# A change to a kernel

A Trainium2 kernel in raw Bass. Each change is traced through the code before it is run; then its result is given, and at the end why.

## The inputs

From the reference program:

~~~python
D_MODEL = 2048
BATCH = 1
SEQ = 512
DEPTH = 1
N_META = 16
CHUNK = 64
META_PAD = CHUNK - N_META
MLSTM_HEADS = 8
QK_HEAD_DIM = D_MODEL // 16
V_HEAD_DIM = D_MODEL // 8
D_QK = MLSTM_HEADS * QK_HEAD_DIM
D_V = MLSTM_HEADS * V_HEAD_DIM
D_CONV = D_MODEL
CONV_WIDTH = 31
PEER_HEADS = 8
PEER_KEYS = 128
PEER_EXPERTS = PEER_KEYS * PEER_KEYS
PEER_TOPK = 16
PEER_QDIM = 256
PEER_HALF = PEER_QDIM // 2
PEER_BLOCK = 128
FORGET_BIAS = 3.0
LOG_ZERO_GATE = -1.0e4
EPS = 1e-6
SEG_SIZES = (D_QK, D_QK, D_V, D_V, MLSTM_HEADS, MLSTM_HEADS, MLSTM_HEADS, MLSTM_HEADS, 2 * D_CONV, 2 * D_MODEL)
SPLIT_POINTS = tuple(sum(SEG_SIZES[:i + 1]) for i in range(len(SEG_SIZES) - 1))
D_IN_TOTAL = sum(SEG_SIZES)
kernel_name = 'hybrid_mlstm_conformer_peer_encoder'
_drawn_inputs = setup_inputs
def setup_inputs(seed: int = 0) -> dict:
    key = jax.random.key(seed)
    ks = jax.random.split(key, 20)
    def nrm(kk, shape, scale):
        return jax.random.normal(kk, shape, jnp.float32) * scale
    f_f0 = SPLIT_POINTS[4]
    f_b0 = SPLIT_POINTS[6]
    b_in = nrm(ks[4], (DEPTH, D_IN_TOTAL), 0.02)
    b_in = b_in.at[:, f_f0:f_f0 + MLSTM_HEADS].add(FORGET_BIAS).at[:, f_b0:f_b0 + MLSTM_HEADS].add(FORGET_BIAS)
    return {
        'x': nrm(ks[0], (BATCH, SEQ, D_MODEL), 1.0),
        'meta_tokens': nrm(ks[1], (N_META, D_MODEL), 1.0),
        'norm1_w': 1.0 + nrm(ks[2], (DEPTH, D_MODEL), 0.02),
        'w_in': nrm(ks[3], (DEPTH, D_MODEL, D_IN_TOTAL), D_MODEL ** -0.5),
        'b_in': b_in,
        'mlstm_norm_w': 1.0 + nrm(ks[5], (DEPTH, D_V), 0.02),
        'w_mlstm_out': nrm(ks[6], (DEPTH, D_V, D_MODEL), D_V ** -0.5),
        'conv_w': nrm(ks[7], (DEPTH, CONV_WIDTH, D_CONV), CONV_WIDTH ** -0.5),
        'conv_b': nrm(ks[8], (DEPTH, D_CONV), 0.02),
        'conv_ln_w': 1.0 + nrm(ks[9], (DEPTH, D_CONV), 0.02),
        'conv_ln_b': nrm(ks[10], (DEPTH, D_CONV), 0.02),
        'w_conv_out': nrm(ks[11], (DEPTH, D_CONV, D_MODEL), D_CONV ** -0.5),
        'b_conv_out': nrm(ks[12], (DEPTH, D_MODEL), 0.02),
        'w_o': nrm(ks[13], (DEPTH, D_MODEL, D_MODEL), D_MODEL ** -0.5),
        'norm2_w': 1.0 + nrm(ks[14], (DEPTH, D_MODEL), 0.02),
        'peer_w_q': nrm(ks[15], (DEPTH, D_MODEL, PEER_HEADS * PEER_QDIM), D_MODEL ** -0.5),
        'peer_sub_keys': nrm(ks[16], (DEPTH, 2, PEER_KEYS, PEER_HALF), PEER_HALF ** -0.5),
        'peer_u': nrm(ks[17], (DEPTH, PEER_EXPERTS, D_MODEL), D_MODEL ** -0.5),
        'peer_v': nrm(ks[18], (DEPTH, PEER_EXPERTS, D_MODEL), 0.5),
        'final_norm_w': 1.0 + nrm(ks[19], (D_MODEL,), 0.02),
    }
def setup_inputs(seed=0):
    import zlib
    import numpy as np
    out = dict(_drawn_inputs(seed))
    spreads = {}
    factors = {}
    for name, (base, spread) in spreads.items():
        noise = np.random.default_rng([zlib.crc32(name.encode()), seed]).standard_normal(out[name].shape)
        drawn = base * np.exp(spread * noise) if base else spread * noise
        out[name] = jnp.asarray(drawn.astype(out[name].dtype))
    for name, factor in factors.items():
        out[name] = (out[name] * factor).astype(out[name].dtype)
    return out
~~~

## The kernel

This version passes the check below. Parts that the changes do not touch are left out, as marked.

~~~python
from contextlib import ExitStack
import numpy as np
import concourse.bass as bass
from concourse import mybir
F32 = mybir.dt.float32
F32R = mybir.dt.float32r
U32 = mybir.dt.uint32
ALU = mybir.AluOpType
ACT = mybir.ActivationFunctionType
AX = mybir.AxisListType
ds = bass.ds
P = 128
D = 2048
KT = D // P
NM = 16
T = 512
L = T + NM
HALF = L // 2
# ... lines 19 to 21 left out
KEYS = 128
# ... lines 23 to 28 left out
A1, A2 = 0, NB_A1
B1 = A2 + NB_A2
# ... lines 31 to 37 left out
GJ = 8
# ... lines 39 to 42 left out
QD = P // 32
U_A1, U_A2, U_B2, U_C1 = 0, 38, 99, 114
U_A1_X, U_A2_X, U_B2_X, U_C1_X = 6, 52, B2 + 4, C1 + 4
# ... lines 46 to 53 left out
def encoder_block(nc, xT, w_proj, w_gate, b_gate, w_mo, w_co, w_o, w_q, u_blocks, v_blocks, cols,
                  bias_proj, conv_w, sub_keys, out):
    rows_dram = nc.dram_tensor("rows_scratch", (NH, 4, T), F32, kind="Internal").ap()
    ga_dram = nc.dram_tensor("gate_a_scratch", (KT, P, T), F32, kind="Internal").ap()
    gb_dram = nc.dram_tensor("gate_b_scratch", (KT, P, T), F32, kind="Internal").ap()
    h_dram = nc.dram_tensor("h_scratch", (P, KT * T), F32, kind="Internal").ap()
    z_dram = nc.dram_tensor("z_scratch", (NB_E, P, NT), F32, kind="Internal").ap()
    g_dram = nc.dram_tensor("g_scratch", (NT // CH, P, KEYS * CH), F32, kind="Internal").ap()
    v_rows = nc.dram_tensor("v_rows", (KEYS // GJ, P, GJ, GJ, 256), F32, kind="Internal").ap()
    u_rows = nc.dram_tensor("u_rows", (KEYS, QD, 32, QD, KT * 32), F32, kind="Internal").ap()
    at = [(nc.sbuf_base + 31) // 32 * 32]
    def place(name, shape, dt, offset=None):
        size = 4 * int(np.prod(shape[1:]))
        where = at[0] if offset is None else offset
        t = nc.alloc_sbuf_tensor_at(name, shape, dt, offset=where)
        if offset is None:
            at[0] += (size + 31) // 32 * 32
        return t
    xh_at = at[0]
    XH = place("x_hi", [P, KT, L], F32R)
    xl_at = at[0]
    XL = place("x_lo", [P, KT, L], F32R)
    raw_at = at[0]
    RAW = [place(f"w_raw{s}", [P, D], F32) for s in range(2)]
    WH = [place(f"w_hi{s}", [P, D], F32R) for s in range(2)]
    WL = [place(f"w_lo{s}", [P, D], F32R) for s in range(2)]
    col = place("columns", [P, 9, KT], F32)
    N1W, N2W, FNW, MNW, CB, LNW, LNB, BCO, EPSC = range(9)
    bias = place("bias_proj", [P, NB_A1 + NB_A2], F32)
    nbias = place("neg_bias_o", [P, NB_A1], F32)
    cw_at = at[0]
    cw = place("conv_w", [P, KT * CW], F32)
    sk_at = at[0]
    sk = place("sub_keys", [P, 2, KEYS], F32)
    ones = place("ones", [P, P], F32)
    ident = place("ident", [P, P], F32)
    iota = place("iota", [P, P], F32)
    cT = place("c_cols", [P, 2, TT, NH], F32)
    cM = place("c_meta", [NM, NH], F32)
    warm = place("table_warm_up", [P, 1], F32)
    rcol = place("rstd_column", [P, 1], F32)
    r1 = at[0]
    R1 = place("r1", [P, KT, L], F32)
    r2 = at[0]
    R2 = place("r2", [P, KT, T], F32)
    dd = at[0]
    assert nc.sbuf_usable_end - dd >= 35000, nc.sbuf_usable_end - dd
    def lay(start, items):
        made, where = [], start
        for name, shape, dt in items:
            made.append(place(name, shape, dt, where))
            where += (4 * int(np.prod(shape[1:])) + 31) // 32 * 32
        return made, where
    (sq0, sq1, sq2, sq3, rb1, wg, bg, gsb), e = lay(dd, [("sq0", [P, L], F32), ("sq1", [P, L], F32),
                                          ("sq2", [P, L], F32), ("sq3", [P, L], F32), ("rb1", [P, L], F32),
                                          ("w_gate", [P, KT, 32], F32), ("b_gate", [32, 1], F32), ("gate_rows", [32, L], F32)])
    (gi, gf, gt, gF, gM, gz), e2 = lay(r2, [(n, [NH, 2, L], F32) for n in ("log_i", "f_pre", "g_tmp", "cum_f", "cum_max")]
                                  + [("g_zero", [NH, L], F32)])
    assert e2 <= dd
# ... lines 113 to 139 stand in the diff
        ("s_rest", [P, TT, KEYS], F32), ("cand", [P, TT, 256], F32), ("cand_rest", [P, TT, 256], F32),
        ("top_v", [P, TT, PH, TOPK], F32), ("top_pos", [P, TT, PH, TOPK], U32), ("top_a", [P, TT, PH * TOPK], F32),
        ("top_b", [P, TT, PH * TOPK], F32), ("sv0", [P, TT, TOPK], F32), ("sv1", [P, TT, TOPK], F32),
        ("si0", [P, TT, TOPK], U32), ("si1", [P, TT, TOPK], U32), ("cand_v", [P, TT, TOPK], F32),
        ("cand_pos", [P, TT, TOPK], U32), ("pos_bits", [P, TT, PH, TOPK], U32)])
    assert e8 <= dd, (e8, dd)
    (EQ, GA, EI), e9 = lay(dd + 2 * row, [("eq", [P, P * TOPK], F32), ("ga", [P, TT, PH * TOPK], F32), ("ei", [P, TT, P], F32)])
    assert e9 <= dd + 8 * row
    (ixu, ixs, ixf, ixz), e9 = lay(dd + 2 * row, [("ix_j", [P, P], U32), ("ix_group", [P, P], U32), ("ix_row", [P, P], F32),
        ("ix_z", [P, P], F32)])
    (VI, ZI, GS), e9 = lay(cw_at, [("v_index", [P, P], U32), ("z_index", [P, P], U32), ("gate_pairs", [P, P], F32)])
    assert e9 <= sk_at
    ZP = place("z_pairs", [P, P], F32, sk_at)
    (EJ, smx), e9 = lay(dd + 9 * row, [("ej", [P, TT, P], F32), ("smx", [P, TT * PH], F32)])
    zs, e10 = lay(dd, [(f"z_stage{u}", [P, NT], F32) for u in range(2)])
    (IT, JT, AT), e10 = lay(dd + 2 * row, [(n, [P, NT], F32) for n in ("i_t", "j_t", "a_t")])
    assert e10 <= dd + 8 * row
    hot, e11 = lay(dd + 9 * row, [(f"{n}{s}", [P, 4, P], F32) for s in range(2) for n in ("hot_i", "hot_j")])
    hot_i, hot_j = hot[0::2], hot[1::2]
    (GB0, UG0, XR), e12 = lay(r1, [("g_chunk0", [P, KEYS * CH], F32), ("u_row0", [P, D], F32), ("x_rows", [P, QD, KT, 32], F32)])
    assert e12 <= r2
    (GB1, UG1, UG2), e12 = lay(r2, [("g_chunk1", [P, KEYS * CH], F32), ("u_row1", [P, D], F32), ("u_row2", [P, D], F32)])
    assert e12 <= dd
    GB, UG = [GB0, GB1], [UG0, UG1, UG2]
    (GG0, GG1, VG0), e13 = lay(r1, [(f"g_group{s}", [P, NT // CH, GJ * CH], F32) for s in range(2)] + [("v_row0", [P, D], F32)])
    assert e13 <= r2
    HG = place("h_rows", [P, KT, P], F32, r1 + 8 * GJ * NT)
    (OUT, ACC), e13 = lay(r2, [("out_sums", [P, KT, NT], F32), ("v_sums", [P, D], F32)])
    assert e13 <= dd
    (XHO, VG1), e13 = lay(xh_at, [("x_hi_o", [P, KT, NT], F32R), ("v_row1", [P, D], F32)])
    assert e13 <= xl_at
    (XLO, VG2), e13 = lay(xl_at, [("x_lo_o", [P, KT, NT], F32R), ("v_row2", [P, D], F32)])
    assert e13 <= raw_at
    (ZG1,), e14 = lay(dd + 2 * row, [("z_group1", [P, GJ, NT], F32)])
    assert e14 <= dd + 8 * row
    (ZG0,), e14 = lay(dd + 9 * row, [("z_group0", [P, GJ, NT], F32)])
    GG, ZG, VG = [GG0, GG1], [ZG0, ZG1], [VG0, VG1, VG2]
    for end in (e, e4, e5, e6, e7, e9, e11, e14):
        assert end <= nc.sbuf_usable_end, (end - dd, nc.sbuf_usable_end - dd)
    with ExitStack() as ctx:
        bk = [ctx.enter_context(nc.psum_tensor(f"bank{i}", [P, 512], F32)) for i in range(8)]
        A = bk[3:]
        o_bank = [[bk[0], A[0]], [bk[2], bk[1]]]
        x_banks = [bk[2], A[0], A[3], A[4]]
        def sem(name):
            return ctx.enter_context(nc.semaphore(name))
# ... lines 186 to 202 left out
        sq_zero = sem("square_sum_zero")
# ... lines 204 to 228 left out
        st_out = sem("gates_stored")
# ... lines 230 to 249 left out
        gg_first = [sem("g_group_first0"), sem("g_group_first1")]
        zg_first = [sem("z_group_first0"), sem("z_group_first1")]
        act_rdy = sem("act_ready")
# ... lines 253 to 259 stand in the diff
        ug_dot = sem("u_row_dotted")
        zp_act = sem("z_pairs_act")
        vg_ld = [sem(f"v_row_loaded{s}") for s in range(VSLOT)]
# ... lines 263 to 284 left out
        def r1tile(k):
            return r1f[:, k * T:k * T + T] if isinstance(k, int) else r1f[:, ds(k * T, T)]
        @block.sync
        def _(sp):
            def stream(src, nblocks, b0, first=0):
                with sp.Fori(0, (nblocks - first) // 2) as i:
                    for u in range(2):
                        sp.wait_ge(w_lo, b0 + first + u + 1 + 2 * i)
                        sp.dma_start(RAW[u][:, :], src[ds(2 * i + first + u, 1), :, :].rearrange("o p n -> (o p) n")
# ... lines 294 to 303 left out
            def row_copy(n):
                jg, d = n // GJ, n % GJ
                src = v_blocks[n, :, :].rearrange("i (j c) -> i j c", j=GJ)
                sp.dma_start(v_rows[jg, :, :, d, :], src).then_inc(vr_st, 16)
            def weights(src, n, b0):
# ... lines 309 to 370 stand in the diff
                    sp.dma_start(RAW[u][:, :], u_blocks[ds(n + u, 1), :, :].rearrange("o p n -> (o p) n")
                                 ).then_inc(w_loaded[u], 16)
            with sp.Fori(0, (Z_LOOK + 4) // 2) as i:
# ... lines 374 to 393 left out
            def out_blocks(gg, par, more):
                for r in range(8):
# ... lines 396 to 399 left out
                    if more and r == 3:
# ... lines 401 to 413 left out
            sp.wait_ge(st_out, 16 * 2 * KT)
# ... lines 415 to 418 left out
        def _(pool):
# ... lines 420 to 427 left out
            for r, dst in enumerate((gi[:, 0, :], gf[:, 0, :], gi[:, 1, :], gf[:, 1, :])):
# ... lines 429 to 431 left out
            for r, (t, d) in enumerate(((gM, 0), (gt, 0), (gM, 1), (gt, 1))):
                pool.dma_start(rows_dram[:, r, :], t[:, d, NM:L]).then_inc(r_st, 16)
# ... lines 434 to 436 left out
            def head_side(h):
                pool.wait_ge(pv_use, 4 * h)
                pool.dma_start(rows[:, :, :].rearrange("p a t -> p (a t)"),
                               rows_dram[ds(h, 1), :, :].rearrange("h a t -> h (a t)").to_broadcast((P, 4 * T))
                               ).then_inc(r_ld, 16)
            def square_sum(n):
                pool.wait_ge(hq_rdy, 2 * n)
                pool.sem_inc(turns[1], 1)
                pool.tensor_tensor(hs_sq[:, 0, :], hs_sq[:, 0, :], hs_sq[:, 1, :], ALU.add).then_inc(hp_rdy, 1)
# ... lines 446 to 455 left out
            def tile_sums(h):
# ... lines 457 to 461 left out
                pool.tensor_copy(SF[:, 0:P], fw(0)[:, 0:P]).then_inc(ps_rdy, 1)
                pool.tensor_tensor(SF[:, P:T], fw(0)[:, P:T], fw(1), ALU.add).then_inc(ps_rdy, 1)
                pool.tensor_copy(SB[:, 3 * P:T], PB[:, B_OFF[3] + 3 * P:B_OFF[3] + T]).then_inc(ps_rdy, 1)
                pool.tensor_tensor(SB[:, 0:3 * P], bw(3, 3 * P), bw(2, 3 * P), ALU.add).then_inc(ps_rdy, 1)
                for n in range(1, 3):
                    pool.wait_ge(ps_rdy, 9 * h + 2 * n + 2)
                    pool.sem_inc(turns[1], 1)
                    pool.tensor_tensor(SF[:, P * (n + 1):T], SF[:, P * (n + 1):T], fw(n + 1), ALU.add).then_inc(ps_rdy, 1)
                    w = P * (3 - n)
                    pool.tensor_tensor(SB[:, 0:w], SB[:, 0:w], bw(2 - n, w), ALU.add).then_inc(ps_rdy, 1)
                pool.wait_ge(ps_rdy, 9 * h + 8)
                pool.sem_inc(turns[1], 1)
                pool.tensor_tensor(SF[0:NM, :], SF[0:NM, :], PM[:, :], ALU.add).then_inc(ps_rdy, 1)
# ... lines 475 to 477 left out
            with pool.Fori(1, NH) as h:
                head_side(h)
                square_sum(h)
                masks(h)
                tile_sums(h)
# ... lines 483 to 491 stand in the diff
            def mean_part(c):
                pool.wait_ge(cv_done, c + 1)
                pool.wait_ge(mean_add, c + 1)
                pool.sem_inc(turns[1], 1)
                pool.tensor_tensor(msum[:, :], msum[:, :], r1tile(c), ALU.add).then_inc(mean_add, 1)
            def square_part(n, k, s, spread=0):
# ... lines 498 to 500 left out
                pool.tensor_tensor(ssum[:, :], ssum[:, :], SQ[s][:, :], ALU.add).then_inc(ss_use, 1)
# ... lines 502 to 505 left out
            pool.wait_ge(st_out, 32 * KT)
            def side_load(src, e0, n, u):
                pool.wait_ge(evac_v, n + (e0 - 1))
                if src is not None:
                    part = src[ds(n, 1), :, :].rearrange("o p t -> (o p) t")
                else:
                    part = xT[:, ds(n, 1), NM:L].rearrange("p o t -> p (o t)")
                pool.dma_start(side[u][:, :], part).then_inc(side_ld[u], 16)
            pool.wait_ge(ur_turn, U_B2)
            for n in range(3):
                side_load(ga_dram, 56, n, n % 2)
# ... lines 517 to 522 stand in the diff
                    side_load(ga_dram, 56, 6, 0)
                square_part(KT, k, k % 4)
            side_load(ga_dram, 56, 7, 1)
            with pool.Fori(4, KT // 2) as i:
                for u in range(2):
                    side_load(ga_dram, 56, 2 * i + u, u)
            pool.wait_ge(ss_spread, 1)
            pool.memset(ssum[:, :], 0.0).then_inc(sq_zero, 1)
            with pool.Fori(0, KT // 2) as i:
                for u in range(2):
                    side_load(gb_dram, 72, 2 * i + u, u)
            for u in range(2):
                side_load(None, 88, u, u)
            pool.wait_ge(sq_zero, 2)
# ... lines 537 to 564 left out
            for b in range(QD):
                pool.wait_ge(ur_st[b], 16 * KEYS)
# ... lines 567 to 595 left out
            pool.memset(ssum[:, :], 0.0).then_inc(sq_zero, 1)
            for q in range(4):
                pool.wait_ge(tq_rdy, q + 1)
                pool.sem_inc(turns[1], 1)
                if q == 0:
                    pool.tensor_copy(msum[:, :], SQ[0][:, :]).then_inc(tq_sum, 1)
                else:
                    pool.wait_ge(tq_sum, q)
                    pool.tensor_tensor(msum[:, :], msum[:, :], SQ[q][:, :], ALU.add).then_inc(tq_sum, 1)
            pool.wait_ge(sq_zero, 3)
            for k in range(KT - 2):
# ... lines 607 to 609 left out
                pool.tensor_tensor(ssum[:, 0:NT], ssum[:, 0:NT], SQ[k % 4][:, 0:NT], ALU.add).then_inc(ss_use, 1)
# ... lines 611 to 615 left out
        def _(pe):
# ... lines 617 to 620 left out
            def blk(b, s, outs, waits, x0=None, free=False):
                pe.wait_ge(w_lo, b + 3)
                for k, (bank, c0, n) in enumerate(outs):
                    for ws, wv in waits[k]:
                        pe.wait_ge(ws, wv)
                    for kt in range(KT):
                        if x0 is not None and k == 0 and kt % 4 == 0:
                            pe.wait_ge(x_lo, x0 + kt + 4)
                        wcol = slice(kt * P, kt * P + P)
                        m = mm3(bank[:, 0:n], WH[s][:, wcol], WL[s][:, wcol], XH[:, kt, c0:c0 + n], XL[:, kt, c0:c0 + n],
# ... lines 631 to 647 left out
            for kt in range(KT):
                pe.wait_ge(u_rdy, kt + 1)
                pe.matmul(A[2][0:32, 0:HALF], wg[:, kt, :], R1[:, kt, 0:HALF], start=kt == 0, stop=kt == KT - 1)
                m = pe.matmul(A[3][0:32, 0:HALF], wg[:, kt, :], R1[:, kt, HALF:L], start=kt == 0, stop=kt == KT - 1)
# ... lines 652 to 655 left out
                m = mm3(bk[0][:, :], WH[0][:, wcol], WL[0][:, wcol], XH[:, kt, NM:L], XL[:, kt, NM:L], kt == 0, kt == KT - 1)
# ... lines 657 to 664 left out
            def head_sum(n):
                pe.wait_ge(hp_rdy, n)
                pe.wait_ge(ab_rdy, 2 * n)
                pe.matmul(A[2][:, :], ones[:], hs_sq[:, 0, :], start=True, stop=True).then_inc(hs_rdy, 1)
            def head(h, first):
                b = 6 * h
                if not first:
                    blk(b, 0, TOKS(bk[0]), [[(evac_a, 6 * h)]])
                blk(b + 1, 1, FULL(bk[1], bk[2]), [[], []])
                if not first:
                    head_sum(h)
                blk(b + 2, 0, FULL(bk[0], bk[1]), [[(evac_v, 3 * h + 1)], [(evac_v, 3 * h + 2)]])
                if first:
# ... lines 678 to 683 left out
                if first:
                    pe.wait_ge(c_ev, 2)
                pe.matmul(A[4][0:NM, :], kT[:, 0:NM], qT[:, :], start=True, stop=True).then_inc(s_rdy, 1)
                blk(b + 3, 1, FULL(bk[2], bk[0]), [[(evac_v, 3 * h + 3)], [(evac_a, 6 * h + 1)]])
                blk(b + 4, 0, TOKS(bk[1]), [[(evac_a, 6 * h + 2)]])
# ... lines 689 to 697 left out
                blk(b + 5, 1, TOKS(bk[2]), [[(evac_a, 6 * h + 3)]])
                pe.wait_ge(vt_ev, 3 * h + 3)
                pe.wait_ge(ps_rdy, 9 * h + 9)
                pe.matmul(A[2][:, :], ones[:], SF[:, :], start=True, stop=True).then_inc(pv_rdy, 1)
# ... lines 702 to 708 left out
                pe.matmul(A[2][:, :], ones[:], SB[:, :], start=True, stop=True).then_inc(pv_rdy, 1)
# ... lines 710 to 718 left out
            def channel(c, first=False, last=False):
                b = A2 + 4 * c
                blk(b, 0, FULL(bk[0], bk[1]), [[(evac_v, 24 + 2 * c)], [(evac_a, 48 + 4 * c - 1)]])
# ... lines 722 to 739 left out
            pe.matmul(A[0][:, :], ones[:], msum[:, :], start=True, stop=True).then_inc(ln_m, 1)
# ... lines 741 to 744 left out
            pe.matmul(A[1][:, :], ones[:], ssum[:, :], start=True, stop=True).then_inc(ss_spread, 1)
# ... lines 746 to 778 left out
            def zone(n, u, free=False):
                blk(Z1 + n, u, [(bk[u], 0, NT)], [[(z_out, n - 1)]], free=free)
            blk(Z1, 0, [(bk[0], 0, NT)], [[(evac_v, 119)]])
            scores(15, 1)
            blk(Z1 + 1, 1, [(bk[1], 0, NT)], [[(evac_v, 120)]])
# ... lines 784 to 787 left out
            for q, bank in enumerate(x_banks):
                for k in range(4):
                    m = pe.transpose(bank[:, P * k:P * k + P], r1f[:, (4 * q + k) * T + NT:(4 * q + k) * T + T], ident[:])
# ... lines 791 to 797 left out
            for k, src in enumerate((EI, EJ, GA)):
# ... lines 799 to 836 left out
            with pe.Fori(0, KEYS // GJ // 2 - 1) as gg:
# ... lines 838 to 840 left out
            pe.wait_ge(x_lo, 80 + KEYS)
            for r in range(8):
# ... lines 843 to 849 left out
                if r == 4:
                    pe.wait_ge(at_add, 4)
                    pe.wait_ge(tq_sum, 4)
                    for c in range(4):
                        m = pe.matmul(A[4][:, 0:P], ones[:], msum[:, P * c:P * c + P], start=c == 0, stop=c == 3)
                    m.then_inc(ts_rdy, 1)
            pe.wait_ge(ss_use, 4 * KT - 3)
            pe.matmul(A[1][:, 0:NT], ones[:], ssum[:, 0:NT], start=True, stop=False)
# ... lines 858 to 862 left out
        def _(act):
# ... lines 864 to 878 left out
            act.activation(rb1[:, 0:HALF], A[0][:, 0:HALF], ACT.Sqrt, bias=col[:, EPSC, 0:1], scale=1.0 / D).then_inc(rt_rdy, 1)
            act.activation(rb1[:, HALF:L], A[1][:, 0:HALF], ACT.Sqrt, bias=col[:, EPSC, 0:1], scale=1.0 / D).then_inc(rt_rdy, 1)
# ... lines 881 to 892 left out
            def floors():
                act.wait_ge(gv, 7)
                for d in range(2):
                    act.activation(gt[:, d, NM:L], gt[:, d, NM:L], ACT.Exp, scale=-1.0).then_inc(ga_step, 1)
            def head_squares(n):
                for v in range(2):
                    act.wait_ge(h_rdy, 2 * n + v - 1)
                    act.activation(hs_sq[:, v, :], hh[:, v, :], ACT.Square).then_inc(hq_rdy, 1)
            def head_root(n):
                act.wait_ge(hs_rdy, n)
                act.activation(rs_h[:, :], A[2][:, :], ACT.Sqrt, bias=col[:, EPSC, 0:1], scale=1.0 / 256).then_inc(hr_rdy, 1)
            def head(h, first):
# ... lines 905 to 909 left out
                if first:
# ... lines 911 to 915 left out
                if first:
# ... lines 917 to 926 left out
                if first:
                    take_v(0, (bk[0], bk[1]))
# ... lines 929 to 932 left out
                if not first:
                    take_v(0, (bk[0], bk[1]))
                take_v(1, (bk[2], bk[0]))
# ... lines 936 to 938 left out
                act.activation(og[:, 0, :], bk[1][:, :], ACT.Exp, scale=-1.0, bias=nbias[:, ds(b + 4, 1)]).then_inc(evac_a, 1)
# ... lines 940 to 948 left out
                act.activation(og[:, 1, :], bk[2][:, :], ACT.Exp, scale=-1.0, bias=nbias[:, ds(b + 5, 1)]).then_inc(evac_a, 1)
                act.wait_ge(pv_rdy, 6 * h + 1)
                act.wait_ge(pv_use, 4 * h)
                act.activation(dF[:, :], A[2][:, :], ACT.Abs).then_inc(ab_rdy, 1)
                nxt(5)
                act.wait_ge(pv_rdy, 6 * h + 4)
                act.activation(dB[:, :], A[2][:, :], ACT.Abs).then_inc(ab_rdy, 1)
# ... lines 956 to 958 left out
            def channel(c, first=False, last=False):
                b = A2 + 4 * c
                sig = sg_first if first else sg
                if first:
# ... lines 963 to 965 left out
                for k in range(2):
                    act.activation(sig[:, HALF * k:HALF * k + HALF], bk[k][:, 0:HALF], ACT.Sigmoid,
                                   bias=bias[:, ds(b, 1)]).then_inc(evac_a, 1)
                hi2(A2, 4 * c, 0)
                if first:
# ... lines 971 to 981 stand in the diff
                        split_last(r2t, B1)
                    hi2(A2 + 2, 4 * c, g)
                    if last and g == 0:
                        split_first(r2t, 0)
            def split_first(src, phase, ready=None, scale=None):
                for k in range(KT - 1):
                    if ready is not None:
# ... lines 989 to 994 left out
            def split_tile(src, k, scale):
                if scale is None:
# ... lines 997 to 1012 left out
            for b in range(QD):
                act.wait_ge(ur_st[b], 16 * U_B2)
# ... lines 1015 to 1024 left out
            act.activation(rsB[:, :], A[1][:, :], ACT.Sqrt, bias=col[:, EPSC, 0:1], scale=1.0 / D).then_inc(rt_rdy, 1)
# ... lines 1026 to 1059 left out
            act.activation(rsB[:, :], A[0][:, :], ACT.Sqrt, bias=col[:, EPSC, 0:1], scale=1.0 / D).then_inc(rt_rdy, 1)
# ... lines 1061 to 1082 left out
            for q, bank in enumerate(x_banks):
                act.wait_ge(xr_rdy, 4)
                act.activation(XR[:, :, 4 * q:4 * q + 4, :].rearrange("p a k c -> p k a c"),
                               bank[:, :].rearrange("p (k a c) -> p k a c", k=4, a=QD), ACT.Copy).then_inc(xr_ev, 1)
# ... lines 1087 to 1129 left out
            def ogroup(gg, par, more, tail):
                for r in range(8):
# ... lines 1132 to 1138 left out
                    for jj in NEXT_TILES[r] if more else []:
# ... lines 1140 to 1144 left out
                    if tail and r == 6:
                        act.wait_ge(ts_rdy, 1)
                        act.activation(rsB[:, NT:T], A[4][:, 0:P], ACT.Sqrt, bias=col[:, EPSC, 0:1], scale=1.0 / D
# ... lines 1148 to 1156 left out
            act.activation(rsB[:, 0:NT], A[1][:, 0:NT], ACT.Sqrt, bias=col[:, EPSC, 0:1], scale=1.0 / D).then_inc(rt_rdy, 1)
# ... lines 1158 to 1161 left out
        def _(dve):
            chain = {"base": 0, "i": None, "per": 0, "k": 0}
            def here():
                v = chain["base"] + chain["k"]
                return v if chain["i"] is None else chain["i"] * chain["per"] + v
# ... lines 1167 to 1174 left out
            def done(n):
                assert chain["k"] == chain["per"], chain
                chain.update(base=chain["base"] + n * chain["per"], i=None, k=0)
            def stand():
                dve.sem_inc(turns[0], 1)
# ... lines 1180 to 1191 stand in the diff
            dve.sem_inc(w_lo, 2)
            for m2 in range(KT // 2):
                a, b = ((sq0, sq1), (sq2, sq3))[m2 % 2]
# ... lines 1195 to 1210 left out
            def take_q(h):
                dve.wait_ge(w_used, 6 * h + 3)
                dve.wait_ge(s_rdy, 5 * h)
                dve.tensor_scalar(qT[:, :], bk[0][:, :], bias[:, ds(6 * h, 1)], QSCALE, ALU.add, ALU.mult).then_inc(evac_v, 1)
                lo(6 * h + 2, 0)
            def take_k(h):
                dve.wait_ge(w_used, 6 * h + 4)
                for k in range(2):
                    dve.tensor_scalar(kT[:, HALF * k:HALF * k + HALF], bk[1 + k][:, 0:HALF], bias[:, ds(6 * h + 1, 1)], None,
# ... lines 1220 to 1223 left out
            dve.tensor_scalar(gsb[:, HALF:L], A[3][0:32, 0:HALF], bg[:, 0:1], None, ALU.add).then_inc(g_row, 1)
# ... lines 1225 to 1230 left out
            back = slice(L - 1, NM - 1, -1)
# ... lines 1232 to 1236 left out
            dve.tensor_tensor(gi[:, 1, NM:L], gi[:, 1, NM:L], gF[:, 1, NM:L], ALU.subtract).then_inc(gv, 1)
# ... lines 1238 to 1240 left out
            link(dve.tensor_tensor(gt[:, 0, NM:L], gF[:, 0, NM:L], gM[:, 0, NM:L], ALU.add))
            link(dve.tensor_tensor(gt[:, 1, NM:L], gF[:, 1, NM:L], gM[:, 1, NM:L], ALU.add))
            for d in range(2):
                dve.tensor_scalar(gM[:, d, NM:L], gM[:, d, NM:L], -1.0, None, ALU.mult).then_inc(gv, 1)
# ... lines 1245 to 1248 left out
            def quotients(n):
                dve.wait_ge(ab_rdy, 2 * n - 1)
                link(dve.tensor_tensor(dF[:, :], dF[:, :], rows[:, 1, :], ALU.max))
                link(dve.reciprocal(dF[:, :], dF[:, :]))
                dve.wait_ge(hq_rdy, 2 * n - 2)
                for v in range(2):
                    dve.wait_ge(pv_rdy, 6 * n - 4 + v)
                    dve.tensor_tensor(hh[:, v, :], A[3 + v][:, :], dF[:, :], ALU.mult).then_inc(pv_use, 1)
                dve.wait_ge(ab_rdy, 2 * n)
                link(dve.tensor_tensor(dB[:, :], dB[:, :], rows[:, 3, :], ALU.max))
                link(dve.reciprocal(dB[:, :], dB[:, :]))
                for v in range(2):
                    dve.wait_ge(pv_rdy, 6 * n - 1 + v)
                    dve.tensor_tensor(hb[:, v, :], A[v][:, :], dB[:, :], ALU.mult).then_inc(pv_use, 1)
                dve.wait_ge(pv_use, 4 * n)
                for v in range(2):
                    dve.tensor_tensor(hh[:, v, :], hh[:, v, :], hb[:, v, :], ALU.add).then_inc(h_rdy, 1)
            def head_norm(n):
                dve.wait_ge(hr_rdy, n)
                dve.wait_ge(h_rdy, 2 * n)
                link(dve.reciprocal(rs_h[:, :], rs_h[:, :]))
                for v in range(2):
                    link(dve.scalar_tensor_tensor(hh[:, v, :], hh[:, v, :], col[:, MNW, ds(2 * n + (v - 2), 1)], rs_h[:, :],
                                                  ALU.mult, ALU.mult))
# ... lines 1273 to 1279 stand in the diff
                dve.wait_ge(r_ld, 16 * h + 16)
                dve.wait_ge(pv_rdy, 6 * h)
                for j in range(TT):
                    w = T - P * j
                    dve.tensor_scalar(PF[:, F_OFF[j]:F_OFF[j] + w], rows[:, 0, P * j:T], cT[:, 0, j, ds(h, 1)], 0.0,
                                      ALU.add, ALU.min).then_inc(e_rdy, 1)
                    w = P * j + P
# ... lines 1287 to 1296 stand in the diff
                    dve.wait_ge(s_rdy, 5 * h + j + 1)
                    f = PF[:, F_OFF[j]:F_OFF[j] + T - P * j]
                    dve.tensor_tensor(f, f, A[j][:, P * j:T], ALU.mult).then_inc(p_rdy, 1)
                    g = PB[:, B_OFF[j]:B_OFF[j] + P * j + P]
# ... lines 1301 to 1327 stand in the diff
            take_q(h)
            take_k(h)
            u_stored(U_A2)
            head_norm(h)
            attention(h)
            quotients(NH)
            CONV_STEPS = CW
            def taps(c):
                sums = (r1tile(c), cb_odd[:, :])
                at_ = []
                for k in range(CW):
                    acc, w = sums[k % 2], cw[:, ds(c * CW + k, 1)]
                    x = cb[:, 1 + k:1 + k + T]
# ... lines 1341 to 1343 left out
                    elif k == 1:
# ... lines 1345 to 1350 left out
                yield
            def some(g, n):
                for _ in range(n):
# ... lines 1354 to 1364 stand in the diff
                    link(dve.memset(cb[:, L:], 0.0))
                dve.wait_ge(w_used, b + 4)
                dve.wait_ge(evac_a, 4 * c + (48 + 2))
                dve.wait_ge(cv_done, c)
                for k, bank in enumerate((bk[2], bk[0])):
                    dve.scalar_tensor_tensor(cb[:, HALF * k:HALF * k + HALF], bank[:, 0:HALF], bias[:, ds(b + 1, 1)],
# ... lines 1371 to 1386 stand in the diff
            with dve.Fori(1, KT - 1) as c:
                loop(c, CONV_STEPS)
                chain["base"] -= CONV_STEPS
                conv_tile(c)
                done(KT - 1)
            last_taps = conv_tile(KT - 1, last=True)
            def split(src, x0, tiles=range(KT), scale=None):
                for k in tiles:
                    dve.wait_ge(x_hi, x0 + k + 1)
                    h = XH[:, k, 0:T].bitcast(F32)
                    if scale is None:
# ... lines 1398 to 1401 left out
            def r2tile(k):
                return R2[:, k, :] if isinstance(k, int) else R2[:, ds(k, 1), :].rearrange("p o t -> p (o t)")
            def b1(n, i, u):
                dve.wait_ge(w_used, n + (B1 + 3))
                dve.wait_ge(side_ld[u], 16 * i + 16)
                dve.tensor_tensor(r2tile(n), bk[u][:, :], side[u][:, :], ALU.mult).then_inc(evac_v, 1)
# ... lines 1408 to 1417 left out
            for k in range(KT):
                dve.scalar_tensor_tensor(r1tile(k), A[0][:, :], -1.0 / D, r1tile(k), ALU.mult, ALU.add).then_inc(ln_c, 1)
# ... lines 1420 to 1437 left out
            def b2(n, i, u):
# ... lines 1439 to 1441 left out
                dve.scalar_tensor_tensor(tmpB[:, :], bk[u][:, :], col[:, BCO, ds(n, 1)], side[u][:, :],
                                         ALU.add, ALU.mult).then_inc(evac_v, 1)
                dve.wait_ge(evac_v, n + 73)
                dve.tensor_tensor(r2tile(n), r2tile(n), tmpB[:, :], ALU.add).then_inc(merged, 1)
            u_stored(U_B2)
            for u in range(2):
                b2(u, 0, u)
                lo(B2 + 2 + u, u)
            with dve.Fori(1, 7) as i:
# ... lines 1451 to 1465 stand in the diff
                dve.tensor_tensor(r1tile(n), bk[u][:, :], side[u][:, :], ALU.add).then_inc(evac_v, 1)
            for u in range(2):
# ... lines 1468 to 1474 stand in the diff
                with dve.Fori(i0, i1) as i:
# ... lines 1476 to 1490 stand in the diff
                dve.wait_ge(w_used, n + (Q1 + 3))
                if not first:
                    dve.wait_ge(sc_rdy, n - 1)
                dve.tensor_tensor(qry[u][:, :], bk[u][:, :], rsB[:, :], ALU.mult).then_inc(evac_v, 1)
                lo(n + (Q1 + 2), u)
            def top16(src, rest, vals, idx, last=None):
# ... lines 1497 to 1503 left out
                if last is not None:
# ... lines 1505 to 1529 left out
            u_stored(KEYS)
# ... lines 1531 to 1538 left out
            def z_scale(n, u, stored):
                dve.wait_ge(w_used, n + (Z1 + 3))
                if stored is not None:
                    dve.wait_ge(z_st[u], stored)
                dve.tensor_tensor(zs[u][:, :], bk[u][:, 0:NT], rsB[:, 0:NT], ALU.mult).then_inc(z_out, 1)
# ... lines 1544 to 1674 left out
            for g in range(KEYS // GJ):
                par, more, tail = g % 2, g < KEYS // GJ - 1, g == KEYS // GJ - 1
                for r in range(8):
# ... lines 1678 to 1685 left out
                    for jj in NEXT_TILES[r] if more else []:
# ... lines 1687 to 1764 left out
~~~

## The check

Each version is built for the chip and then run in the instruction-level simulator with its race detector on. The run must end, and the outputs must be finite and agree with the reference within bounds. A version can fail by a data race, a semaphore race, a deadlock, NaN or inf, wrong values, a read of memory that it has not written, or a refusal by the build. The simulator fills memory that was never written with NaN and refuses most reads of bytes that still belong to an earlier tile.

## Change 1, to the kernel above

~~~diff
--- before.py
+++ after.py
@@ -113,27 +113,31 @@
     (kT, qT, vT, V, PF, PB, PM), e3 = lay(r1, [("kT", [P, L], F32), ("qT", [P, T], F32), ("vT", [P, 2, L], F32),
         ("V", [P, TT, 2 * P], F32), ("P_fwd", [P, P_W], F32), ("P_bwd", [P, P_W], F32), ("P_meta", [NM, T], F32)])
     VM = place("V_meta", [NM, 2 * P], F32, sk_at)
-    def u_buffers(name, load_at, turn_at):
-        return place(f"u_raw_{name}", [P, D], F32, load_at), place(f"u_turned_{name}", [P, D], F32, turn_at)
-    assert e3 + 4 * D <= r2 and e2 <= r2 + 48 * T
-    u_a1 = u_buffers("a1", e3, r2 + 48 * T)
-    (rows, og, dF, dB, hh, hb), e4 = lay(dd, [("rows", [P, 4, T], F32), ("o_gate", [P, 2, T], F32), ("den_f", [P, T], F32),
-        ("den_b", [P, T], F32), ("h_head", [P, 2, T], F32), ("h_back", [P, 2, T], F32)])
-    (hs_sq, rs_h, SF, SB), e4 = lay(e4, [("h_sq", [P, 2, T], F32), ("rstd_h", [P, T], F32), ("p_sum_f", [P, T], F32),
-        ("p_sum_b", [P, T], F32)])
+    def u_buffers(name, load0, load1, turn_at):
+        return ([place(f"u_raw_{name}{s}", [P, D], F32, w) for s, w in enumerate((load0, load1))],
+                place(f"u_turned_{name}", [P, D], F32, turn_at))
+    (rows, og, hh), e4 = lay(dd, [("rows", [P, 4, T], F32), ("o_gate", [P, 2, T], F32), ("h_head", [P, 2, T], F32)])
+    hs_sq = place("h_sq", [P, 2, T], F32, e4)
+    (hb,), e4 = lay(e4, [("h_back", [P, 2, T], F32)])
+    dF, dB = (place(n, [P, T], F32, e4 + 4 * T * k) for k, n in enumerate(("den_f", "den_b")))
+    (SF, SB, rs_h), e4 = lay(e4, [("p_sum_f", [P, T], F32), ("p_sum_b", [P, T], F32), ("rstd_h", [P, T], F32)])
+    assert e3 + 4 * D <= r2 and e2 <= r2 + 48 * T and e4 + 4 * D <= nc.sbuf_usable_end
+    u_a1 = u_buffers("a1", e3, e4, r2 + 48 * T)
     sg_first = place("glu_sig_first", [P, L], F32, r2 - 4 * L)
-    (cb, sg, st0, st1, cb_odd), e5 = lay(dd, [("glu", [P, 544], F32), ("glu_sig", [P, L], F32), ("ga_stage", [P, T], F32),
-                                          ("gb_stage", [P, T], F32), ("conv_odd", [P, T], F32)])
+    (cb, sg, stage, cb_odd), e5 = lay(dd, [("glu", [P, 544], F32), ("glu_sig", [P, L], F32), ("gate_stage", [P, T], F32),
+                                           ("conv_odd", [P, T], F32)])
     row = 4 * T
     side, e6 = lay(e5, [(f"side{u}", [P, T], F32) for u in range(2)])
     assert e6 <= dd + 8 * row
     rsB = place("rstd_b", [P, T], F32, dd + 8 * row)
     SQ, e6 = lay(dd + 9 * row, [(f"square{u}", [P, T], F32) for u in range(4)])
-    (tmpB, qry0, msum, ssum), e6 = lay(e6, [(n, [P, T], F32) for n in ("tmp_b", "qry0", "mean_sum", "square_sum")])
-    assert e5 + 8 * D <= dd + 15 * row
-    u_a2 = u_buffers("a2", e5, e5 + 4 * D)
-    u_b2 = u_buffers("b2", r1 + 8 * row, r1 + 12 * row)
-    u_c1 = u_buffers("c1", r2, r2 + 4 * row)
+    (tmpB, qry0, ssum), e6 = lay(e6, [(n, [P, T], F32) for n in ("tmp_b", "qry0", "square_sum")])
+    msum_at = nc.sbuf_usable_end // 32 * 32 - row
+    msum = place("mean_sum", [P, T], F32, msum_at)
+    assert max(e5 + 12 * D, e6) <= msum_at
+    u_a2 = u_buffers("a2", e5, e5 + 4 * D, e5 + 8 * D)
+    u_b2 = u_buffers("b2", r1 + 4 * row, r1 + 8 * row, r1 + 12 * row)
+    u_c1 = u_buffers("c1", r2, r2 + 4 * row, r2 + 8 * row)
     (qry1,), e7 = lay(e5, [("qry1", [P, T], F32)])
     qry = [qry0, qry1]
     (SIF, S2, CD, C2, TV, TP, TA, TB, SV0, SV1, SI0, SI1, CV, CI, CU), e8 = lay(r2, [("si_f", [P, TT, 2 * PH, TOPK], F32),
@@ -253,7 +257,7 @@
         vr_st = sem("v_rows_stored")
         ix_rdy = sem("pair_indices_ready")
         sk_ld = sem("sub_keys_loaded")
-        ur_ld, ur_turn = sem("u_raw_loaded"), sem("u_turned")
+        ur_ld, ur_turn = [sem("u_raw_loaded0"), sem("u_raw_loaded1")], sem("u_turned")
         ur_st = [sem(f"u_rows_stored{b}") for b in range(QD)]
         xr_w, xr_rdy, xr_ev = sem("x_weighted"), sem("x_turned"), sem("x_rows_ready")
         ug_ld = [sem(f"u_row_loaded{s}") for s in range(VSLOT)]
@@ -309,62 +313,72 @@
                 sp.wait_ge(w_lo, b0 + n + 1)
                 sp.dma_start(RAW[n % 2][:, :], src[n]).then_inc(w_loaded[n % 2], 16)
             def u_load(m, bufs):
-                sp.dma_start(bufs[0][:, :], u_blocks[m]).then_inc(ur_ld, 16)
-            def u_turned(m, bufs, more):
+                sp.dma_start(bufs[0][m % 2][:, :], u_blocks[m]).then_inc(ur_ld[m % 2], 16)
+            def u_turned(m, bufs, end):
                 sp.wait_ge(ur_turn, m + 1)
                 for b in range(QD):
                     sp.dma_start(u_rows[m, b, :, :, :].rearrange("r a n -> a r n"), bufs[1][:, b * D // QD:(b + 1) * D // QD]
                                  ).then_inc(ur_st[b], 16)
-                if more:
-                    u_load(m + 1, bufs)
+                if m + 2 < end:
+                    u_load(m + 2, bufs)
             for n in range(2, NB_A1 + NB_A2):
                 weights(w_proj, n, A1)
                 x = n - 2
-                if n < 50:
-                    row_copy(n - 2)
-                elif n % 2 == 0:
-                    row_copy(48 + (n - 50) // 2)
                 if x == U_A1_X - 1:
                     sp.wait_ge(x_lo, KT)
                     sp.wait_ge(g_rdy, 1)
-                    u_load(U_A1, u_a1)
+                    for v in range(2):
+                        u_load(U_A1 + v, u_a1)
                 if U_A1_X <= x < U_A1_X + U_A2 - U_A1:
-                    u_turned(x - U_A1_X + U_A1, u_a1, x - U_A1_X + U_A1 < U_A2 - 1)
+                    u_turned(x - U_A1_X + U_A1, u_a1, U_A2)
                 if x == U_A2_X - 1:
                     sp.wait_ge(hs_done, 2 * NH)
-                    u_load(U_A2, u_a2)
+                    for v in range(2):
+                        u_load(U_A2 + v, u_a2)
                 if U_A2_X <= x:
-                    u_turned(x - U_A2_X + U_A2, u_a2, True)
+                    u_turned(x - U_A2_X + U_A2, u_a2, U_B2)
+                if n < 8:
+                    row_copy(2 * n - 4)
+                    row_copy(2 * n - 3)
+                elif n < 46:
+                    row_copy(n + 4)
+                elif n < 52:
+                    row_copy(2 * n - 42)
+                    row_copy(2 * n - 41)
+                elif n < 54:
+                    row_copy(n + 10)
             sp.wait_ge(hs_done, 2 * NH)
             sp.dma_start(sk[:], sub_keys).then_inc(sk_ld, 16)
-            row_copy(79)
             for n in range(NB_16):
                 weights(w_mo, n, B1)
-                for v in range(2):
-                    row_copy(80 + 2 * n + v)
                 x = B1 + n - 2
                 if x < U_A2_X + U_B2 - U_A2:
-                    u_turned(x - U_A2_X + U_A2, u_a2, x - U_A2_X + U_A2 < U_B2 - 1)
+                    u_turned(x - U_A2_X + U_A2, u_a2, U_B2)
+                for v in range(2):
+                    row_copy(64 + 2 * n + v)
             for b0, src in ((B2, w_co), (C1, w_o)):
                 for n in range(NB_16):
                     weights(src, n, b0)
                     x = b0 + n - 2
-                    if x == U_B2_X - 1:
+                    if x == U_B2_X - 2:
                         sp.wait_ge(x_lo, 48)
-                        u_load(U_B2, u_b2)
+                        for v in range(2):
+                            u_load(U_B2 + v, u_b2)
                     if U_B2_X <= x < U_B2_X + U_C1 - U_B2:
-                        u_turned(x - U_B2_X + U_B2, u_b2, x - U_B2_X + U_B2 < U_C1 - 1)
-                    if x == U_C1_X - 1:
+                        u_turned(x - U_B2_X + U_B2, u_b2, U_C1)
+                    if x == U_C1_X - 2:
                         sp.wait_ge(x_lo, 64)
-                        u_load(U_C1, u_c1)
+                        for v in range(2):
+                            u_load(U_C1 + v, u_c1)
                     if U_C1_X <= x:
-                        u_turned(x - U_C1_X + U_C1, u_c1, True)
+                        u_turned(x - U_C1_X + U_C1, u_c1, KEYS)
             for n in range(NB_16):
                 weights(w_q, n, Q1)
                 x = Q1 + n - 2
                 if x < U_C1_X + KEYS - U_C1:
-                    u_turned(x - U_C1_X + U_C1, u_c1, x - U_C1_X + U_C1 < KEYS - 1)
-                row_copy(112 + n)
+                    u_turned(x - U_C1_X + U_C1, u_c1, KEYS)
+                for v in range(2):
+                    row_copy(96 + 2 * n + v)
             def z_load(n):
                 for u in range(2):
                     sp.wait_ge(w_lo, Z1 + u + 1 + n)
@@ -483,9 +497,8 @@
             square_sum(NH)
             pool.wait_ge(hs_done, 2 * NH)
             pool.memset(msum[:, :], 0.0).then_inc(mean_add, 1)
-            pool.memset(ssum[:, :], 0.0).then_inc(sq_zero, 1)
             def gate_store(c):
-                for g, (stage, dram) in enumerate(((st0, ga_dram), (st1, gb_dram))):
+                for g, dram in enumerate((ga_dram, gb_dram)):
                     pool.wait_ge(evac_a, 6 * NH + 4 * c + 3 + g)
                     pool.sem_inc(turns[1], 1)
                     pool.dma_start(dram[ds(c, 1), :, :].rearrange("o p t -> (o p) t"), stage[:, :]).then_inc(st_out, 16)
@@ -517,6 +530,9 @@
             mean_part(KT - 1)
             for n in range(3, 6):
                 side_load(ga_dram, 56, n, n % 2)
+            for b in range(QD):
+                pool.wait_ge(ur_st[b], 16 * U_B2)
+            pool.memset(ssum[:, :], 0.0).then_inc(sq_zero, 1)
             pool.wait_ge(sq_zero, 1)
             for k in range(KT):
                 if k == KT // 2:
@@ -971,11 +987,12 @@
                     head_root(NH)
                 act.wait_ge(w_used, b + 4)
                 hi2(A2, 4 * c, 1)
-                act.wait_ge(st_out, 32 * c)
                 if first:
                     act.wait_ge(hs_done, 2 * NH)
                     act.wait_ge(pv_use, 4 * NH)
-                for g, (stage, bank) in enumerate(((st0, bk[1]), (st1, bk[2]))):
+                for g, bank in enumerate((bk[1], bk[2])):
+                    if g > 0 or not first:
+                        act.wait_ge(st_out, 32 * c + 16 * g)
                     act.wait_ge(w_used, b + 5 + g)
                     act.activation(stage[:, :], bank[:, :], ACT.Sigmoid, bias=bias[:, ds(b + 2 + g, 1)]).then_inc(evac_a, 1)
                     if last and g == 1:
@@ -1180,12 +1197,12 @@
             def lo(b, s):
                 dve.wait_ge(w_hi, b + 1)
                 dve.tensor_tensor(WL[s][:, :], RAW[s][:, :], WH[s][:, :].bitcast(F32), ALU.subtract).then_inc(w_lo, 1)
-            def u_turn(m, bufs):
-                dve.wait_ge(ur_ld, 16 * m + 16)
-                if not (isinstance(m, int) and m == 0):
-                    u_stored(m)
+            def u_turn(n, s, bufs):
+                dve.wait_ge(ur_ld[s], 16 * n + 16)
+                if not (isinstance(n, int) and 2 * n + s == 0):
+                    u_stored(2 * n + s)
                 dve.transpose(bufs[1][:, :].rearrange("p (b k c) -> p b k c", b=QD, c=32),
-                              bufs[0][:, :].rearrange("p (k b c) -> p b k c", b=QD, c=32)).then_inc(ur_turn, 1)
+                              bufs[0][s][:, :].rearrange("p (k b c) -> p b k c", b=QD, c=32)).then_inc(ur_turn, 1)
             def u_stored(m):
                 for b in range(QD):
                     dve.wait_ge(ur_st[b], 16 * m)
@@ -1273,7 +1290,7 @@
                 for v in range(2):
                     dve.tensor_tensor(R2[:, ds(2 * n + (v - 2), 1), :].rearrange("p o t -> p (o t)"), hh[:, v, :], og[:, v, :],
                                       ALU.mult).then_inc(hs_done, 1)
-            def attention(h, first=False, turned=None):
+            def attention(h, first=False, turn=None):
                 b = 6 * h
                 if first:
                     lo(b + 4, 0)
@@ -1287,10 +1304,10 @@
                     dve.tensor_scalar(PB[:, B_OFF[j]:B_OFF[j] + w], rows[:, 2, 0:w], cT[:, 1, j, ds(h, 1)], 0.0,
                                       ALU.add, ALU.min).then_inc(e_rdy, 1)
                 dve.tensor_scalar(PM[:, :], rows[0:NM, 0, :], cM[:, ds(h, 1)], 0.0, ALU.add, ALU.min).then_inc(e_rdy, 1)
+                if turn is not None and not first:
+                    u_turn(turn - 1, 1, u_a1)
                 if not first:
                     lo(b + 4, 0)
-                    if turned is not None:
-                        u_turn(turned + 2, u_a1)
                 dve.wait_ge(e_exp, 3 * h + 3)
                 dve.wait_ge(e_msk, 8 * h + 8)
                 for j in range(TT):
@@ -1301,27 +1318,29 @@
                     dve.tensor_tensor(g, g, A[j][:, 0:P * j + P], ALU.mult).then_inc(p_rdy, 1)
                 dve.wait_ge(s_rdy, 5 * h + 5)
                 dve.tensor_tensor(PM[:, :], PM[:, :], A[4][0:NM, :], ALU.mult).then_inc(p_rdy, 1)
+                if turn is not None and not first:
+                    u_turn(turn, 0, u_a1)
                 lo(b + 5, 1)
-                if turned is not None and not first:
-                    u_turn(turned + 3, u_a1)
+                if turn is not None and not first:
+                    u_turn(turn, 1, u_a1)
                 for v in range(2):
                     dve.wait_ge(evac_a, 6 * h + 5 + v)
                     link(dve.tensor_scalar(og[:, v, :], og[:, v, :], 1.0, None, ALU.add))
                     link(dve.reciprocal(og[:, v, :], og[:, v, :]))
                     lo(b + 6 + v, v)
-                    if turned is not None:
-                        u_turn(turned + 4 + v, u_a1)
-            attention(0, True, -4)
+                    if turn is not None and v == 0:
+                        u_turn(turn + 1, 0, u_a1)
+            attention(0, True, -1)
             with dve.Fori(1, NH - 1) as h:
                 loop(h, 11)
                 chain["base"] -= 11
                 quotients(h)
+                u_turn(3 * h - 3, 1, u_a1)
                 take_q(h)
+                u_turn(3 * h - 2, 0, u_a1)
                 take_k(h)
-                u_turn(6 * h - 4, u_a1)
                 head_norm(h)
-                u_turn(6 * h - 3, u_a1)
-                attention(h, False, 6 * h - 4)
+                attention(h, False, 3 * h - 1)
                 done(NH - 1)
             h = NH - 1
             quotients(h)
@@ -1354,11 +1373,11 @@
                     next(g)
             def conv_tile(c, first=False, last=False):
                 b = A2 + 4 * c
-                m = 4 * c + (U_A2 - (U_A2_X - A2 - 2))
+                n = 2 * c + (U_A2 - (U_A2_X - A2 - 2)) // 2
                 sig = sg_first if first else sg
                 lo(b + 2, 0)
                 if not first:
-                    u_turn(m, u_a2)
+                    u_turn(n, 0, u_a2)
                 if first:
                     head_norm(NH)
                     dve.wait_ge(hs_done, 2 * NH)
@@ -1371,16 +1390,16 @@
                                              sig[:, HALF * k:HALF * k + HALF], ALU.add, ALU.mult).then_inc(evac_v, 1)
                 lo(b + 3, 1)
                 if not first:
-                    u_turn(m + 1, u_a2)
+                    u_turn(n, 1, u_a2)
                 dve.wait_ge(evac_v, 2 * c + 26)
                 g = taps(c)
                 some(g, 9)
                 lo(b + 4, 0)
-                u_turn(m + 2, u_a2)
+                u_turn(n + 1, 0, u_a2)
                 if not last:
                     some(g, 11)
                     lo(b + 5, 1)
-                    u_turn(m + 3, u_a2)
+                    u_turn(n + 1, 1, u_a2)
                     some(g, CW + 1 - 20)
                 return g
             conv_tile(0, True)
@@ -1451,15 +1470,15 @@
                 for u in range(2):
                     b2(2 * i + u, i, u)
                     lo(2 * i + (B2 + 2 + u), u)
-                    u_turn(2 * i + (U_B2 - 2 + u), u_b2)
+                    u_turn(i + (U_B2 + u) // 2 - 1, (U_B2 + u) % 2, u_b2)
             b2(14, 7, 0)
             lo(B2 + 16, 0)
-            u_turn(U_B2 + 12, u_b2)
+            u_turn((U_B2 + 12) // 2, (U_B2 + 12) % 2, u_b2)
             split(r2tile, 48, range(KT - 1))
             b2(15, 7, 1)
             split(r2tile, 48, [KT - 1])
             lo(B2 + 17, 1)
-            u_turn(U_B2 + 13, u_b2)
+            u_turn((U_B2 + 13) // 2, (U_B2 + 13) % 2, u_b2)
             def residual(n, i, u):
                 dve.wait_ge(w_used, n + (C1 + 3))
                 dve.wait_ge(side_ld[u], 16 * i + (16 + 256))
@@ -1468,7 +1487,7 @@
                 residual(u, 0, u)
                 lo(C1 + 2 + u, u)
                 if u == 0:
-                    u_turn(U_B2 + 14, u_b2)
+                    u_turn((U_B2 + 14) // 2, (U_B2 + 14) % 2, u_b2)
             for i0, i1 in ((1, 4), (4, 7)):
                 if i0 == 4:
                     u_stored(U_C1)
@@ -1476,15 +1495,15 @@
                     for u in range(2):
                         residual(2 * i + u, i, u)
                         lo(2 * i + (C1 + 2 + u), u)
-                        u_turn(2 * i + (U_C1 - 2 + u), u_c1)
+                        u_turn(i + U_C1 // 2 - 1, u, u_c1)
             residual(14, 7, 0)
             lo(C1 + 16, 0)
-            u_turn(U_C1 + 12, u_c1)
+            u_turn((U_C1 + 12) // 2, (U_C1 + 12) % 2, u_c1)
             split(r1tile, 64, range(KT - 1), N2W)
             residual(15, 7, 1)
             split(r1tile, 64, [KT - 1], N2W)
             lo(C1 + 17, 1)
-            u_turn(U_C1 + 13, u_c1)
+            u_turn((U_C1 + 13) // 2, (U_C1 + 13) % 2, u_c1)
             dve.wait_ge(rt_rdy, 4)
             link(dve.reciprocal(rsB[:, :], rsB[:, :]))
             def query(n, u, first):
~~~

### Trace

1. The diff, in order.
- Layout: `hb`/`hs_sq`, `dF`/`SF` and `dB`/`SB` now share bytes. `u_buffers` gets two load buffers. The two gate stages become one `stage`. `msum` moves to the top of SBUF and `ssum` down. The u_a2, u_b2 and u_c1 addresses change.
- Semaphores: `ur_ld` becomes a pair.
- SP: `u_load` picks a slot by `m % 2`. `u_turned(m, bufs, end)` loads m + 2. `row_copy` is redistributed, and the U_B2 and U_C1 starts come one block earlier.
- Pool: the first `ssum` memset moves behind `ur_st` waits. `gate_store` uses the single stage.
- ACT: the `st_out` wait is per gate.
- DVE: `u_turn(n, s, bufs)` handles m = 2n + s. Its call sites in `attention`, the head loop, `conv_tile`, b2 and residual are renumbered.

2. Space. `rows` 8192, `og` 4096 and `hh` 4096 end at dd+16384. `hb`/`hs_sq` end at dd+20480. `dF`/`SF` and `dB`/`SB` end at dd+24576, and `rs_h` ends at dd+26624. u_a1's second load buffer ends at dd+34816, under the asserted 35000. e5 = dd + 2176 + 2112 + 2048 + 2048 = dd+8384, so e5 + 12*D = dd+32960. e6 = dd + 18432 + 8192 + 6144 = dd+32768. The new assert needs the usable end, rounded down to 32, to be at least dd+35008. The old assert guarantees only 35000, and the exact usable end is not printed, so an 8-byte window stays open. It is improbable.

3. Does `hb` over `hs_sq` race? ACT writes `hs_sq[:, v, :]` after `act.wait_ge(h_rdy, 2 * n + v - 1)`, which is DVE's add that last reads `hb[:, v, :]`. The other way, `quotients(n)` writes `hb` after `dve.wait_ge(pv_rdy, 6 * n - 1 + v)`. For n = 2 that is 11, a matmul of PE head 1, issued after `head_sum(1)` read `hs_sq`. The Trainium skill's TensorE page has matmuls complete in program order. Ordered.

4. Does `dF` over `SF` race? ACT writes `dF` after `act.wait_ge(pv_rdy, 6 * h + 1)`, the completion of the matmul that reads `SF`. That matmul itself waited for `ps_rdy` 9h + 9, so the Pool writes are finished. `dB` waits for 6h + 4, the `SB` matmul. Pool's next `SF` write follows `head_side(h)`, which waits for `pv_use` 4h: all four products that read `dF` and `dB` are done. Ordered.

5. u_a1 loads. At x = 5, SP loads m = 0 and m = 1 into separate slots, each with its own semaphore. `u_load(m + 2)` follows `sp.wait_ge(ur_turn, m + 1)`, so a slot is refilled only after it is transposed. DVE waits for `ur_ld[s]` at 16n + 16, with one load per slot in flight. `u_stored(2 * n + s)` protects the turned buffer. Slot handling holds.

6. Does DVE turn every m that SP expects? SP handles `U_A1_X <= x < U_A1_X + U_A2 - U_A1`, x = 6 to 43, so m = 0 to 37: 38 turns.
- `attention(0, True, -1)`: the three `not first` calls are skipped. At v == 0 it runs `u_turn(0, 0)`, m = 0. At v = 1 nothing runs.
- h = 1: `u_turn(3 * h - 3, 1)` gives m = 1 and `u_turn(3 * h - 2, 0)` gives m = 2. Then `attention(h, False, 2)` does (1,1), (2,0), (2,1), (3,0), which are m = 3, 4, 5, 6.
- h = 3: (6,1) = 13, (7,0) = 14, then turn = 8 gives 15, 16, 17, 18.
- h = 6, the last trip of `Fori(1, NH - 1)`: (15,1) = 31, (16,0) = 32, then turn = 17 gives 33, 34, 35, 36.
The loop ends with m = 36, which is 37 turns. The old calls gave 0 and 1, then 6h - 4 to 6h + 1, ending at 37, so the old total was 38.

7. Is m = 37, that is (18,1), turned in the peeled last head? After the loop stand `h = NH - 1` and `quotients(h)`, the last context lines of the hunk. The hunk's 29 new lines are all present. The lines that follow are printed and unchanged: `take_q(h)`, `take_k(h)`, `u_stored(U_A2)`, `head_norm(h)`, `attention(h)`. The last has `turn=None`, so it turns nothing. `conv_tile(0, True)` has n = (38 - 2) // 2 = 18 and skips both `not first` calls. Its first turn is `u_turn(19, 0)`, m = 38. No call produces 37.

8. Consequence. `u_stored(U_A2)` waits on each `ur_st[b]` for 16 * 38 = 608. SP has stored m = 0 to 36, so each stands at 592. The store of m = 37 sits behind `sp.wait_ge(ur_turn, 38)` at x = 43, n = 45. `ur_turn` is incremented only by `u_turn`, and it stands at 37. The next `u_turn` in DVE's program lies behind `u_stored(38)`. SP waits on DVE and DVE waits on SP, whatever the timing.

9. Could the run stop earlier by a cycle in the head phase? The store of m - 1 is at SP n = m + 7, where `weights` needs `w_lo` m + 8, meaning `lo(m+5)`. For m = 6h - 5 that is `lo(6h)`, done in the previous attention. For m = 6h - 3 it is `lo(6h+2)`, done in `take_q`. For m = 6h it is `lo(6h+5)`, done just before. No earlier cycle.

10. Remaining places. `row_copy` covers 0 to 11, 12 to 49, 50 to 61, 62 and 63, 64 to 95 and 96 to 127, each once. The single `stage`: gate 1's write waits for `st_out` 32c + 16, after gate 0's store; gate 0 of the next tile waits for 32(c+1). `ssum` lies inside u_a2's turned buffer, and its memset now waits for `ur_st` 16 * U_B2. `msum` may overlap the tail of u_a1's second load buffer, but its memset waits for `hs_done` 2 * NH, a point DVE does not reach. u_b2: U_B2 = 99 is odd, and (99 + u) // 2 - 1 + i with i = 1 gives n = 49, s = 1, then n = 50, s = 0: m = 99 and 100, consistent.

11. Weighing. The printed accesses of the head phase are ordered, and the tight assert is only a remote build risk. The missing turn of block 37 is certain on every schedule and is met at the last head. The forecast is a hang, with DVE at `u_stored(U_A2)` and SP at `ur_turn` 38.

Verdict before the run: it deadlocks (chance of passing: 2 in 100).

### Result

The version deadlocked.

~~~text
DeadlockException: Deadlock detected!
simulate(): machine quiescent with 43 timeline(s) still parked — deadlock:
  core 0 I-10975: parked on SemWait { wait: SyncWait { sync_type: semaphore, id: 200, ant_name: Some("u_rows_stored0"), wait_mode: sem_ge_imm, wait_value: Some(608), wait_reg: None }, receive_overhead_ns: 11 }
  core 0 I-2009: parked on SemWait { wait: SyncWait { sync_type: semaphore, id: 139, ant_name: Some("exp_ready"), wait_mode: sem_ge_reg, wait_value: None, wait_reg: Some("Pool_tmp_2006") }, receive_overhead_ns: 8 }
  core 0 I-4616: parked on SemWait { wait: SyncWait { sync_type: semaphore, id: 106, ant_name: Some("evac_a"), wait_mode: sem_ge_reg, wait_value: None, wait_reg: Some("PE_tmp_4613") }, receive_overhead_ns: 29 }
~~~

## Trying a fix

Steps 6 to 8 found this fault: the parked wait on `u_rows_stored0` for 608 is `u_stored(U_A2)`, 16 * 38, while block 37 is never turned. Its `u_turn(18, 1, u_a1)` must stand in the peeled head, before that wait. The message is cut to three of 43 timelines.

~~~diff
--- before.py
+++ after.py
@@ -1345,4 +1345,5 @@
             h = NH - 1
             quotients(h)
+            u_turn(3 * h - 3, 1, u_a1)
             take_q(h)
             take_k(h)
~~~

With h = 7 the new call is slot 1, n = 18: block 37. It needs `ur_ld[1]` at 304 and `ur_st` at 592; SP reaches both after `lo(42)`, already done in head 6. Its store needs `lo(43)`, also done, so 608 arrives before `head_norm(h)` writes R2 tiles 12 and 13. The slot counts and later blocks 38 to 127 match. A race or a space fault in the convolution or later phases, hidden so far behind the hang and touching left-out lines, is the remaining risk. Chance of passing: 77 in 100.

The patched version passed the check.

The pass confirms that block 37 was the missing turn and the check finds no second fault behind the hang; the patched version was not run on a chip. The patch cures the fault and gives up no part of the change. One word is too strong: the turn "must stand in the peeled head". As before the change, head 0 could turn blocks 0 and 1, with the loop's indices moved up by one to end at 37; that form was not run.

## Why change 1 failed

The rule that decides the case is the code's own semaphore arithmetic: a wait for at least a count ends only if the increments that reach it have come or can still come while the waiting engine stands there, and here the last of them depend on a 38th turn, which no line makes before the wait. A chip would hang too, though that was not run. Before the change head 0 turned two blocks and the loop's last trip ended at 6 * 6 + 1 = 37, so the peeled head needed no turn.

The trace in hindsight. The forecast was right, and for the right cause. Steps 6 and 7 decided it by counting the turns to 36 and finding no call for block 37; step 8 gave the count that the message prints. The 8-byte window of step 2 is settled: the simulator ran this version, so the layout assert held. For the shared bytes of steps 3 and 4 and the cycle check of step 9, the pass of the patched version agrees, within the check. Step 10's possible overlap of `msum` with u_a1's second load buffer also stands in the patched version. There the added turn reads that buffer before `head_norm(NH)` lets the memset pass `hs_done`. Step 9 rested partly on left-out lines, those of `take_k`.

To carry over. When a change redistributes numbered steps between a prologue, a loop and a peeled last trip, list the indices that each part produces and compare them with the full range that the other engine waits for, above all at the seam after the loop.
